# A change to a kernel

A Trainium2 kernel in raw Bass. Each change is traced through the code before it is run; then its result is given, and at the end why.

## The inputs

From the reference program:

~~~python
D_MODEL = 1024
BATCH = 1
SEQ = 512
DEPTH = 1
GRID_W = 64
CTX_LEN = 256
FF_HALF = 2816
F_GROUPS = 4
F_GROUP_DIM = 128
F_WIDTH = F_GROUPS * F_GROUP_DIM
M_HEADS = 4
M_HEAD_DIM = 256
M_WIDTH = M_HEADS * M_HEAD_DIM
CONV_K = 3
CHUNK = 128
N_ADA = 9
EPS = 1e-6
COL_F = 0
COL_Q = COL_F + F_WIDTH
COL_K = COL_Q + M_WIDTH
COL_V = COL_K + M_WIDTH
COL_O = COL_V + M_WIDTH
COL_GATES = COL_O + M_WIDTH
COL_BR = COL_GATES + 4 * M_HEADS
IN_WIDTH = COL_BR + 2 * D_MODEL
DN_HEADS = 8
DN_HEAD_DIM = 128
DN_DIM = DN_HEADS * DN_HEAD_DIM
DN_CHUNK = 64
CONV_WIDTH = 4
SGU_GROUPS = 8
SGU_GROUP_DIM = 128
SGU_DIM = SGU_GROUPS * SGU_GROUP_DIM
SGU_CHUNK = 128
N_GROUPS = 4
EXPERTS_PER_GROUP = 4
N_EXPERTS = N_GROUPS * EXPERTS_PER_GROUP
TOP_K_IN_GROUP = 2
EXPERT_FF = 256
DEEPNORM_ALPHA = (2.0 * DEPTH) ** 0.25
DEEPNORM_BETA = (8.0 * DEPTH) ** -0.25
LN_EPS = 1e-5
NORM_EPS = 1e-6
PROJ_SIZES = (3 * DN_DIM, DN_DIM, DN_HEADS, DN_HEADS, 2 * SGU_DIM, D_MODEL, D_MODEL)
def setup_inputs(seed=0):
    out = dict(first_inputs(seed))
    for name, value in second_inputs(seed + 1).items():
        if name != "x":
            out[name + "_2"] = value
    return out
def setup_inputs(seed=0):
    import zlib
    import numpy as np
    out = dict(_drawn_inputs(seed))
    spreads = {}
    factors = {'conv_b': 36.957,
     'head_g': 2.782,
     'sgu_ln_g_2': 5.486,
     'sgu_ln_b_2': 30.532,
     'router_group_b_2': 6.702,
     'router_expert_b_2': 29.398,
     'ln2_b_2': 2.851,
     'dn_norm_g_2': 2.803,
     'spatial_b_2': 2.76}
    for name, (base, spread) in spreads.items():
        noise = np.random.default_rng([zlib.crc32(name.encode()), seed]).standard_normal(out[name].shape)
        drawn = base * np.exp(spread * noise) if base else spread * noise
        out[name] = __import__('jax').numpy.asarray(drawn.astype(out[name].dtype))
    for name, factor in factors.items():
        out[name] = (out[name] * factor).astype(out[name].dtype)
    return out
~~~

## The kernel

This version passes the check below. Parts that the changes do not touch are left out, as marked.

~~~python
import contextlib
import numpy as np
import concourse.bass as bass
from concourse import mybir
F32 = mybir.dt.float32
F32R = mybir.dt.float32r
ALU = mybir.AluOpType
ACT = mybir.ActivationFunctionType
ds = bass.ds
P = 128
D = 1024
KT = D // P
T = 512
TC = 256
W = T + TC
FFH = 2816
HTILES = FFH // P // 2
ADA = 9
MH = 4
DH = 256
NCH = T // P
NCC = TC // P
DNH = 8
# ... lines 24 to 40 left out
TMP = CONST + 4608
MAIN = TMP + 5 * W * 4 + 1024
# ... lines 43 to 47 left out
PARAM_AT = {}
_at = 0
for _n, _s in PARAM_SIZES:
    PARAM_AT[_n] = _at
# ... lines 52 to 59 left out
START = {}
_at = 0
for _n, _s, _f in STREAM:
    START[_n] = (_at, _at + _s)
# ... lines 64 to 95 left out
def one_block(e):
    with e.nc.Block() as block:
        e.block, e.open_stages = block, []
        yield
    e.block = None
    for stage in e.open_stages:
        stage.close()
def slots(eng, a, b, body, straight=False):
    at = 0
# ... lines 105 to 163 left out
        at = (n * kt + k) * P
# ... lines 165 to 178 left out
        bank = e.bank[2 * p + t // 2] if t < NCH else e.bank[4 + p]
# ... lines 180 to 201 left out
        self.used, self.parted, self.turned, self.mixed, self.chain = (
            self.st.sem(n) for n in ("used", "parted", "turned", "mixed", "chain"))
# ... lines 204 to 217 left out
        at = PARAM_AT["b_ada"] + 2 * n0
# ... lines 219 to 222 left out
        e, V = self.e, self.e.nc.vector
# ... lines 224 to 241 left out
    def pe(self, pe, i):
        if i > 1:
            pe.wait_ge(self.parted, PER_STEP * (i - 1))
            for r in range(PER_STEP):
                n = PER_STEP * (i - 2) + r
                last = self.turn(self.e.bank[7][:, SLOT + 4 * r:SLOT + 4 * r + 4], self.part[n % 4])
            last.then_inc(self.turned, 1)
        if i <= self.steps:
            for r in range(PER_STEP):
                pe.wait_ge(self.landed[r], 16 * i)
                if i > 1 and r == PER_STEP - 1:
                    pe.wait_ge(self.mixed, i - 1)
                self.product(self.out(r), self.ring[r]).then_inc(self.used, 1)
# ... lines 255 to 270 left out
class FirstNorm:
    def __init__(self, e, uh, ul):
        self.e, self.uh, self.ul = e, uh, ul
# ... lines 274 to 279 left out
        self.acc, self.rstd = st.sb("acc", [P, W], TMP + 2 * W * 4), st.sb("rstd", [P, W], TMP + 4 * W * 4)
# ... lines 281 to 303 left out
    def pe(self, pe):
        nc, e = self.e.nc, self.e
        def turn(out, r0, r1):
            pe.wait_ge(self.parted, r1)
            for r in range(r0, r1):
                last = e.cond.turn(out[:, 4 * (r - r0):4 * (r - r0) + 4], self.part[r])
            return last
        pe.wait_ge(self.silu, 2)
        pe.wait_ge(self.params_in, 48)
        for r in range(EARLY):
            pe.wait_ge(self.landed[r], 16)
            e.cond.product(self.out[r], self.ada[r]).then_inc(self.used, 1)
            if r == 0:
                pe.wait_ge(self.summed, KT)
                for c, s in parts_of(W):
                    last = nc.tensor.matmul(e.bank[6 + s][:, 0:c.stop - c.start], e.mean_ones[:, :], self.acc[:, c],
                                            start=True, stop=True)
                last.then_inc(self.mean_ready, 1)
            if r in (3, 5, 7):
                turn(e.bank[5][:, 4 * (r - 3):4 * (r - 1)], r - 3, r - 1)
            if r == 7:
                turn(e.bank[5][:, 24:32], 6, 8).then_inc(self.turned, 1)
        turn(e.bank[7][:, 0:4], 8, 9).then_inc(self.turned, 1)
    def act(self, act):
# ... lines 328 to 340 left out
        for k in range(KT):
            act.wait_ge(self.x_in[2 * k // KT], 16)
            if k >= 2:
                act.wait_ge(self.summed, k - 1)
# ... lines 345 to 354 left out
        for k in range(KT):
            act.wait_ge(self.scaled, k + 1)
            if k >= 4:
                act.wait_ge(self.lo_ready, k - 3)
# ... lines 359 to 363 left out
            nc.scalar.activation(self.uh[:, k, :], self.t[k % 4][:, :], ACT.Copy).then_inc(self.hi_ready, 1)
# ... lines 365 to 367 left out
    def dve(self, dve):
        nc, e = self.e.nc, self.e
        V = nc.vector
# ... lines 371 to 380 left out
        for k in range(KT):
            dve.wait_ge(self.squared, k + 1)
            if k == 0:
                V.tensor_copy(self.acc[:, :], self.sq[0][:, :]).then_inc(self.summed, 1)
            else:
                dve.wait_ge(self.summed, k)
                V.tensor_tensor(self.acc[:, :], self.acc[:, :], self.sq[k % 2][:, :], ALU.add).then_inc(self.summed, 1)
        dve.wait_ge(self.std_ready, 1)
        V.reciprocal(self.rstd[:, :], self.acc[:, :]).then_inc(self.rstd_ready, 1)
# ... lines 390 to 397 left out
        for k in range(KT):
            dve.wait_ge(self.hi_ready, k + 1)
            V.tensor_tensor(self.ul[:, k, :], self.t[k % 4][:, :], self.uh[:, k, :].bitcast(F32), ALU.subtract
                            ).then_inc(self.lo_ready, 1)
# ... lines 402 to 406 left out
class RunningSum:
    def __init__(self, e, st, w, squares):
# ... lines 409 to 412 left out
        self.acc = st.sb("run_acc", [P, w], TMP + 4 * W * 4)
        self.summed = st.sem("run_summed")
    def dve_start(self, dve):
        self.e.nc.vector.memset(self.acc[:, :], 0.0).then_inc(self.summed, 1)
# ... lines 417 to 420 left out
    def dve(self, dve, y, i, p, g):
# ... lines 422 to 425 left out
        dve.wait_ge(self.summed, i + 1)
        self.e.nc.vector.tensor_tensor(self.acc[:, :], self.acc[:, :], self.sq[p][:, :] if self.squares else y, ALU.add
                                       ).then_inc(self.summed, 1)
class NormFront:
# ... lines 430 to 435 stand in the diff
            self.normed, self.hi_ready, self.lo_ready, self.kept, self.stored = (self.st.sem(n) for n in (
                "mean_ready", "std_ready", "rstd_ready", "scaled", "added", "squared", "sq_summed", "normed",
                "hi_ready", "lo_ready", "kept", "stored"))
    def r(self, n, s):
        if self.rstd is not None:
            return self.rstd[:, slice(T, W) if s else slice(0, T)]
        bank = self.e.bank[(4, 6)[n] + s]
# ... lines 443 to 452 left out
                sp.wait_ge(self.added, KT)
            sp.dma_start(self.store, self.y[:, :, 0:T]).then_inc(self.stored, 16)
            sp.wait_ge(self.stored, 16)
    def pe(self, pe):
# ... lines 457 to 462 stand in the diff
        if self.pre is not None:
            pe.wait_ge(self.std_ready, 1)
            for k in range(KT):
                pe.wait_ge(self.squared, k + 1)
                for c, s in parts_of(self.w):
                    last = nc.tensor.matmul(self.r(1, s), e.mean_ones[:, :], self.sq[k % 2][:, c], start=k == 0,
                                            stop=k == KT - 1)
                last.then_inc(self.sq_summed, 1)
    def act(self, act):
# ... lines 472 to 476 left out
        if self.post is not None:
            act.wait_ge(self.mean_ready, 1)
            root(0)
            for k in range(KT):
                act.wait_ge(self.added, k + 1)
                if self.pre is None:
                    nc.scalar.activation(self.uh[:, k, :], self.t(k, 0), ACT.Copy)
# ... lines 484 to 498 left out
    def dve(self, dve):
# ... lines 500 to 511 left out
        if self.post is not None:
# ... lines 513 to 515 left out
            for k in range(KT):
                if k + 1 < KT:
                    if k:
                        dve.wait_ge(self.added, k)
                    if self.pre is None and k >= 3:
                        dve.wait_ge(self.lo_ready, k - 2)
# ... lines 522 to 533 left out
        if self.pre is not None:
            scale(0, e.gs, self.pre, self.normed, 1)
            for k in range(KT):
                if k + 1 < KT:
                    if k + 1 >= self.ring:
                        dve.wait_ge(self.lo_ready, k + 2 - self.ring)
                    scale(k + 1, e.gs, self.pre, self.normed, 1)
                dve.wait_ge(self.hi_ready, k + 1)
                for c, s in parts_of(self.w):
                    last = nc.vector.scalar_tensor_tensor(self.ul[:, k, c], self.t(k, s, 1),
                                                          e.mods[:, 3 * self.pre * KT + k, s:s + 1],
                                                          self.uh[:, k, c].bitcast(F32), ALU.add, ALU.subtract)
                last.then_inc(self.lo_ready, 1)
    def lo_of_out(self, dve, k):
        dve.wait_ge(self.kept, k + 1)
        self.e.nc.vector.tensor_tensor(self.ul[:, k, :], self.t(k, 0), self.uh[:, k, :].bitcast(F32), ALU.subtract
                                       ).then_inc(self.lo_ready, 1)
def tile_at(t, i):
    return t[:, i, :] if isinstance(i, int) else t[:, ds(i, 1), :].rearrange("p a w -> p (a w)")
def ffn(e, name, up, down, w, htiles, uh, ul, y, hid_at, front=None, late_load=None, cond=None):
    st = Stage(e, name)
    nc = e.nc
    hh = st.sb("hh", [P, htiles, w], hid_at, F32R)
    hl = st.sb("hl", [P, htiles, w], hid_at + htiles * w * 4, F32R)
    sil = [st.sb(f"sil{r}", [P, w], TMP + r * W * 4) for r in range(2)]
# ... lines 559 to 564 stand in the diff
    with block_of(e) as block:
        @block.sync
        def _(sp):
            if front is not None:
# ... lines 569 to 587 left out
        def _(pe):
            if front is not None:
                front.pe(pe)
            for half in range(2):
                def up_slot(nm, i, p, g, ih, gh, ready=None):
                    pe_slot_begin(e, pe, g)
                    pe_feature_major(e, p, KT, 2, uh, ul, ctx, ready=ready).then_inc(e.slot_done, 1)
                g0, g1 = START[f"{up}{half}"]
                if front is not None and half == 0:
                    slots(pe, g0, g0 + 1, lambda *s: up_slot(*s, ready=lambda k: pe.wait_ge(front.lo_ready, k + 1)))
# ... lines 598 to 610 left out
                slots(pe, d0, d0 + 1, lambda *s: down_slot(*s, ready=lambda k: pe.wait_ge(lo_ready, htiles * half + k + 1)))
# ... lines 612 to 637 left out
        def _(dve):
# ... lines 639 to 643 left out
            for half in range(2):
                def mul_slot(nm, i, p, g, ih, gh):
# ... lines 646 to 653 left out
                    nc.vector.tensor_tensor(tile_at(hl, i), v[p][:, :], tile_at(hh, i).bitcast(F32), ALU.subtract
                                            ).then_inc(lo_ready, 1)
# ... lines 656 to 688 left out
        self.straight = straight
        self.seg, self.pe_body, self.act_body, self.dve_body, self.ready = seg, pe_body, act_body, dve_body, ready
        self.act_start, self.dve_start, self.sp_start, self.sp_end, self.stages = (
            act_start, dve_start, sp_start, sp_end, stages)
# ... lines 693 to 703 left out
        def body(nm, i, p, g, ih, gh, ready=None):
# ... lines 705 to 723 left out
def products(e, runs):
    sp_span, pool_span = feed_ahead(e, START[runs[-1].seg][1])
    with block_of(e) as block:
        @block.sync
        def _(sp):
            products_sp(e, sp, runs, sp_span)
            for r in runs:
                if r.sp_end is not None:
                    r.sp_end(sp)
        @block.gpsimd
        def _(pool):
            feed_pool(e, pool, pool_span)
        @block.tensor
        def _(pe):
            products_pe(e, pe, runs)
        @block.scalar
        def _(act):
            products_act(e, act, runs)
        @block.vector
        def _(dve):
            products_dve(e, dve, runs)
    for r in runs:
        for st in r.stages:
            st.close()
def project_1(e, uh, ul, K, Q, V, XF, bias_tok, front, rows):
# ... lines 749 to 754 left out
    GR = rows.GR
# ... lines 756 to 760 left out
    with block_of(e) as block:
# ... lines 762 to 774 left out
        def _(pe):
            front.pe(pe)
            def fm(ntile, ctx, ready=None):
                def body(nm, i, p, g, ih, gh):
                    pe_slot_begin(e, pe, g)
                    pe_feature_major(e, p, KT, ntile, uh, ul, ctx, ready=ready).then_inc(e.slot_done, 1)
                return body
            def tm(ctx):
                def body(nm, i, p, g, ih, gh):
                    pe_slot_begin(e, pe, g)
                    pe_token_major(e, p, 256, uh, ul, ctx).then_inc(e.slot_done, 1)
                return body
            slots(pe, *START["gates"], fm(1, True, ready=lambda k: pe.wait_ge(front.lo_ready, k + 1)))
# ... lines 788 to 888 left out
GRID = 64
FQ = GRID // 2 + 1
FH = T // GRID * FQ
class Fourier:
    def __init__(self, e, XF, yh, yl, at, c_at, uh, ul):
        self.e, self.st, self.XF, self.yh, self.yl, self.uh, self.ul = e, Stage(e, "four"), XF, yh, yl, uh, ul
        sb = self.st.sb
        self.dft_t, self.dft_c = sb("dft_t", [P, 2, NCH, FH], at), sb("dft_c", [P, 3, P], c_at)
        self.AB = sb("ab", [P, 2, 4, FH], at + 16384)
        self.y = [sb(f"y{r}", [P, T], TMP + r * T * 4) for r in range(2)]
        self.const_in, self.ab_psum, self.ab_ready, self.y_psum, self.y_part, self.hi_ready, self.lo_ready, self.u_in = (
            self.st.sem(n) for n in ("const_in", "ab_psum", "ab_ready", "y_psum", "y_part", "hi_ready", "lo_ready",
                                     "u_in"))
        self.dft_in = [self.st.sem(f"dft_in{s}") for s in range(2)]
    def sp_tables(self, sp):
        d = self.e.dram
        for s in range(2):
            sp.dma_start(self.dft_t[:, s, :, :], d["dft_t"][:, s]).then_inc(self.dft_in[s], 16)
        sp.dma_start(self.dft_c[:, :, :], d["dft_c"]).then_inc(self.const_in, 16)
    def sp_reload(self, sp):
        d = self.e.dram
# ... lines 910 to 916 stand in the diff
            pe.wait_ge(self.dft_in[s], 16)
            if n >= 2:
                pe.wait_ge(self.ab_ready, n - 1)
            for t in range(NCH):
                last = nc.tensor.matmul(e.bank[n % 2][:, 0:FH], self.XF[:, t, gc * P:(gc + 1) * P],
                                        self.dft_t[:, s, t, :], start=t == 0, stop=t == NCH - 1)
# ... lines 923 to 937 stand in the diff
        nc, e = self.e.nc, self.e
        for n in range(8):
            act.wait_ge(self.ab_psum, n + 1)
            nc.scalar.activation(self.AB[:, n // 4, n % 4, :], e.bank[n % 2][:, 0:FH], ACT.Copy
                                 ).then_inc(self.ab_ready, 1)
        for gc in range(4):
            act.wait_ge(self.y_part, 3 * gc + 3)
            nc.scalar.activation(self.yh[:, gc, :], self.y[gc % 2][:, :], ACT.Copy).then_inc(self.hi_ready, 1)
    def dve(self, dve):
        nc, e = self.e.nc, self.e
# ... lines 948 to 954 stand in the diff
                                  mirror[:, T - FH - 1:FQ - 3:-1].rearrange("p (r q) -> p r q", q=FQ - 2)
                                  ).then_inc(self.y_part, 1)
            dve.wait_ge(self.y_part, 3 * gc + 3)
            dve.wait_ge(self.hi_ready, gc + 1)
            nc.vector.tensor_tensor(self.yl[:, gc, :], self.y[gc % 2][:, :], self.yh[:, gc, :].bitcast(F32), ALU.subtract
                                    ).then_inc(self.lo_ready, 1)
STEPS = [[(T + P * j, None) for j in range(NCC)] + [(P * j, j) for j in range(NCH)],
         [(T + P * j, None) for j in reversed(range(NCC))] + [(P * j, j) for j in reversed(range(NCH))]]
class ScanRows:
    def __init__(self, e, GR, LF, B, RM, ZERO, MP, GC, AE):
        self.e, self.st = e, Stage(e, "rows")
        self.GR, self.LF, self.B, self.RM, self.ZERO, self.MP, self.GC, self.AE = GR, LF, B, RM, ZERO, MP, GC, AE
# ... lines 967 to 973 left out
    def act_gates(self, act):
        nc, R = self.e.nc, 36
        act.wait_ge(self.pre_ready, 1)
        nc.scalar.activation(self.B[:, :], self.LF[:, :], ACT.Abs).then_inc(self.abs_ready, 1)
        act.wait_ge(self.abs_ready, 1)
        nc.scalar.activation(self.RM[:, :], self.B[:, :], ACT.Exp, scale=-1.0).then_inc(self.exp_ready, 1)
        act.wait_ge(self.exp_ready, 1)
        nc.scalar.activation(self.B[:, :], self.RM[:, :], ACT.Ln, bias=self.e.one_col[0:R, 0:1]).then_inc(self.ln_ready, 1)
# ... lines 982 to 985 left out
    def dve_gates(self, dve):
        nc, R, link = self.e.nc, 36, self.link
        nc.vector.tensor_copy(self.LF[:, :], self.GR[64:64 + R, :]).then_inc(self.pre_ready, 1)
        nc.vector.memset(self.ZERO[:, :], 0.0)
        link(dve, nc.vector.memset(self.MP[:, :], 0.0))
    def dve_sums(self, dve):
        nc, R, link = self.e.nc, 36, self.link
        GR, LF, B, RM, ZERO = self.GR, self.LF, self.B, self.RM, self.ZERO
# ... lines 994 to 1004 left out
    def dve_step(self, dve, j):
        nc, link, walk = self.e.nc, self.link, self.walk
        GR, LF, B, RM, MP = self.GR, self.LF, self.B, self.RM, self.MP
# ... lines 1008 to 1018 left out
    def dve_rows(self, dve):
        B, RM = self.B, self.RM
        self.e.nc.vector.scalar_tensor_tensor(B[:, :], B[:, :], -1.0, RM[:, :], ALU.mult, ALU.subtract
                                              ).then_inc(self.rows_ready, 1)
    def pe(self, pe):
        e, R, n = self.e, 36, NCH + NCC
        pe.wait_ge(self.rows_ready, 1)
        for m, (rows, bank, at) in enumerate(((self.LF, 6, 0), (self.B, 6, n * R), (self.GR, 7, 0))):
            for c in range(n):
                last = e.nc.tensor.matmul(e.bank[bank][:, at + c * R:at + (c + 1) * R], rows[0:R, c * P:(c + 1) * P],
                                          e.ident[0:R, 0:R], start=True, stop=True)
        last.then_inc(self.col_psum, 1)
    def act_columns(self, act):
        act.wait_ge(self.col_psum, 1)
        n = (NCH + NCC) * 36
        self.e.nc.scalar.activation(self.AE[:, :], self.e.bank[6][:, 0:2 * n], ACT.Exp).then_inc(self.col_ready, 1)
# ... lines 1035 to 1038 left out
def scan(e, Q, K, V, C, S, HT, RM, LF, GC, AE, DEC, SEL, MASK, tnum_at, four):
# ... lines 1040 to 1044 left out
    NG = len(groups)
    lat = [j >= NCC for j, _ in groups]
    upd = [j < NC - 1 for j, _ in groups]
    fresh = [j < NCC + NCH // 2 for j, _ in groups]
    count = lambda what, g: sum(what[:g])
    first = [lat[g] and fresh[g] for g in range(NG)]
    again = [lat[g] and not fresh[g] for g in range(NG)]
# ... lines 1052 to 1056 left out
    sel_in, zeroed, dec_psum, dec_ready, turned, kept, bc_done, w1_done, wm_done, sw_done, kw_done, num_done, inter_done, aged, upd_done,         c_done, t_done, rd_done, h_first, h_scaled, h_again, chain = (
# ... lines 1058 to 1071 left out
    with block_of(e) as block:
        @block.sync
        def _(sp):
            sp.dma_start(SEL[:, :], e.dram["sel"]).then_inc(sel_in, 16)
            sp.dma_start(MASK[:, :], e.dram["scan_mask"]).then_inc(sel_in, 16)
            sp.wait_ge(sel_in, 32)
            sp.wait_ge(kept, len(turns))
            sp.wait_ge(kw_done, count(upd, NG))
            four.sp_tables(sp)
            sp.wait_ge(inter_done, MH * count(lat, NG))
            sp.wait_ge(h_again, count(again, NG))
            four.sp_reload(sp)
        @block.tensor
        def _(pe):
# ... lines 1086 to 1107 left out
            def unit(g, h):
# ... lines 1109 to 1111 left out
                if lat[g]:
                    n = MH * count(lat, g) + h
                    inter, intra = e.bank[2 + n % 2][:, 0:NV], e.bank[4 + n % 2][:, 0:NV]
                    pe.wait_ge(c_done, 2 * (MH * count(upd, g - 2) + h + 1))
                    if n >= 2:
                        pe.wait_ge(aged, n - 1)
                        pe.wait_ge(t_done, n - 1)
# ... lines 1119 to 1121 left out
                    pe.wait_ge(sw_done, count(lat, g) + 1)
# ... lines 1123 to 1138 left out
            for d in range(2):
                for h in range(MH):
                    last = nc.tensor.matmul(e.bank[6 + d][:, h * NC:(h + 1) * NC], SEL[32 * d:32 * d + MH, h * P:(h + 1) * P],
                                            LF[32 * d:32 * d + MH, (0 if d else P - 1)::P], start=True, stop=True)
            last.then_inc(dec_psum, 1)
            for g in range(NG):
                if g + 1 < NG:
                    spread(g + 1)
                for n in turns_of(g):
                    turn(n)
                if g == count([not x for x in lat], NG):
                    pe.wait_ge(kept, len(turns))
                for h in range(MH):
# ... lines 1152 to 1158 stand in the diff
                kind, c, m = turns[n]
                act.wait_ge(turned, n + 1)
                out = S[:, c, :, :] if kind == "s" else K[:, 4 * m:4 * m + 4, c * P:(c + 1) * P]
                nc.scalar.activation(out, e.bank[2 + n % 4][:, :].rearrange("p (m c) -> p m c", c=P), ACT.Copy,
                                     scale=DH ** -0.5).then_inc(kept, 1)
            def weigh(g):
                j, d, c, ch, end = where(g)
                act.wait_ge(w1_done, g + 1)
                if g:
                    act.wait_ge(kw_done, count(upd, g))
                if g and lat[g - 1]:
                    act.wait_ge(sw_done, count(lat, g))
# ... lines 1171 to 1181 left out
            def age(g, h):
# ... lines 1183 to 1186 left out
                if h == 0 and n >= 2:
                    act.wait_ge(h_first, count(first, g - 1))
                    if count(again, g - 1):
                        act.wait_ge(h_again, count(again, g - 1))
                nc.scalar.activation(TN[r][:, h, :], e.bank[2 + u % 2][:, 0:NV], ACT.Copy, scale=AE[:, at:at + 1]
                                     ).then_inc(aged, 1)
            def settle(g):
                j, d, c, ch, end = where(g)
                act.wait_ge(rd_done, count(lat, g) + 1)
# ... lines 1196 to 1221 left out
        def _(pool):
            for g in range(NG):
                if again[g]:
                    j, d, c, ch, end = where(g)
                    r = count(lat, g) % 2
                    pool.wait_ge(rd_done, count(lat, g) + 1)
                    pool.wait_ge(h_first, count(first, NG))
# ... lines 1229 to 1232 left out
                    pool.wait_ge(h_scaled, count(again, g) + 1)
                    hv = HT[:, ch, :].rearrange("p (h c) -> p h c", c=DH)
                    nc.gpsimd.tensor_tensor(hv, hv, TN[r][:, :, 0:DH], ALU.add).then_inc(h_again, 1)
        @block.vector
        def _(dve):
# ... lines 1238 to 1253 left out
            def score(g):
# ... lines 1255 to 1260 left out
                nc.vector.tensor_tensor(SW[n % 2][:, :, :], S[:, ch, :, :], WM[:, :, :], ALU.mult).then_inc(sw_done, 1)
            def unit(g, h):
                j, d, c, ch, end = where(g)
                cs = C[2 * h + d]
                if lat[g]:
# ... lines 1266 to 1270 left out
                    nc.vector.tensor_tensor(TN[r][:, h, :], TN[r][:, h, :], e.bank[4 + u % 2][:, 0:NV], ALU.add
                                            ).then_inc(t_done, 1)
                if upd[g]:
# ... lines 1274 to 1277 left out
                    else:
                        dve.wait_ge(c_done, 2 * (MH * count(upd, g - 2) + h + 1))
# ... lines 1280 to 1283 left out
            def settle(g):
                j, d, c, ch, end = where(g)
                n = count(lat, g)
                r = n % 2
                den, em = TN[r][:, :, DH], AE[:, NC * R + ch * R + 32 * d:NC * R + ch * R + 32 * d + MH]
                dve.wait_ge(t_done, MH * (n + 1))
# ... lines 1290 to 1292 left out
            for t in C[:-1]:
                nc.vector.memset(t[:, :, :], 0.0)
            link(nc.vector.memset(C[-1][:, :, :], 0.0))
            dve.wait_ge(sel_in, 32)
            shift(0)
            for g in range(NG):
                if g + 1 < NG:
                    shift(g + 1)
                for h in range(MH):
                    unit(g, h)
                    if h == 1 and g + 1 < NG and lat[g + 1]:
                        score(g + 1)
# ... lines 1305 to 1310 stand in the diff
    def __init__(self, e, name, x, heads, rstd, gain, gate, oh, ol, factor=None):
        self.e, self.st, self.heads, self.wide, self.factor = e, Stage(e, name), heads, D // heads, factor
        self.x, self.rstd, self.gain, self.gate, self.oh, self.ol = x, rstd, gain, gate, oh, ol
        self.stats = self.st.sb("stats", [P, NCH, heads, 6], TMP)
        self.mv = self.st.sb("mv", [P, NCH * heads, 2], TMP + 1024)
        self.ms, self.sd = (self.st.sb(n, [P, NCH * heads], TMP + 1280 + m * 128) for m, n in enumerate(("ms", "sd")))
        self.v = [self.st.sb(f"v{b}", [P, T], TMP + 1536 + b * T * 4) for b in range(2)]
        self.chain, self.ms_ready, self.sd_ready, self.scaled, self.turned, self.v_ready, self.hi_ready, self.lo_ready = (
            self.st.sem(n) for n in ("chain", "ms_ready", "sd_ready", "scaled", "turned", "v_ready", "hi_ready",
                                     "lo_ready"))
    def dve_norm(self, dve):
# ... lines 1322 to 1351 left out
    def act_norm(self, act):
# ... lines 1353 to 1355 left out
    def dve_start(self, dve):
        pass
    def pe(self, pe, i):
        e = self.e
        pe.wait_ge(self.scaled, 1)
        if i:
            pe.wait_ge(self.v_ready, 2 * i)
        for n in range(2):
            for c in range(NCH):
                cols = slice((2 * i + n) * P, (2 * i + n + 1) * P)
                last = e.nc.tensor.transpose(e.bank[6 + n][:, c * P:(c + 1) * P], self.x[:, c, cols], e.ident[:, :])
            last.then_inc(self.turned, 1)
# ... lines 1368 to 1371 left out
    def dve(self, dve, i):
        nc = self.e.nc
        if i:
            dve.wait_ge(self.lo_ready, 2 * i)
# ... lines 1376 to 1379 left out
        for n in range(2):
            dve.wait_ge(self.hi_ready, 2 * i + n + 1)
            nc.vector.tensor_tensor(tile2(self.ol, i, n), self.v[n][:, :], tile2(self.oh, i, n).bitcast(F32),
                                    ALU.subtract).then_inc(self.lo_ready, 1)
def column_of(e, at, i, n):
    return e.params[:, at + 2 * i + n:at + 2 * i + n + 1] if isinstance(i, int) else e.params[:, ds(at + n + 2 * i, 1)]
def tile2(t, i, n):
    return t[:, 2 * i + n, :] if isinstance(i, int) else t[:, ds(n + 2 * i, 1), :].rearrange("p a w -> p (a w)")
def product_act(e, seg, xh, xl, out, func, bias=None, norm=None, norm_ready=None, **more):
    def pe_body(pe, p, i, ready):
        return pe_feature_major(e, p, KT, 2, xh, xl, False, between=norm and (lambda: norm.pe(pe, i)), ready=ready)
    def act_body(act, i, p, g):
        if norm is not None:
            norm.act(act, i)
        act.wait_ge(e.slot_done, g + 1)
        for n in range(2):
            b = {} if bias is None else {"bias": column_of(e, PARAM_AT[bias], i, n)}
            last = e.nc.scalar.activation(tile2(out, i, n), e.bank[2 * p + n][:, :], func, **b)
        last.then_inc(e.acc_free, 1)
    def start(eng):
        eng.wait_ge(e.acc_free, norm_ready)
    def dve_start(dve):
        start(dve)
        norm.dve_start(dve)
    if norm is not None:
        more = dict(act_start=start, dve_start=dve_start, dve_body=lambda dve, i, p, g: norm.dve(dve, i),
                    stages=(norm.st,), **more)
    return Product(seg, pe_body, act_body, **more)
def product_gate(e, seg, kt, xh, xl, gate, ready=None):
    def dve_start(dve):
        dve.wait_ge(e.acc_free, START[seg][0])
    def dve_body(dve, i, p, g):
        dve.wait_ge(e.slot_done, g + 1)
        for n in range(2):
            t = tile2(gate, i, n)
            last = e.nc.vector.tensor_tensor(t, t, e.bank[2 * p + n][:, :], ALU.mult)
        last.then_inc(e.acc_free, 1)
    return Product(seg, lambda pe, p, i, ready: pe_feature_major(e, p, kt, 2, xh, xl, False, ready=ready),
                   dve_body=dve_body, dve_start=dve_start, ready=ready)
def product_gate_split(e, seg, xh, xl, gate, other, yh, yl, ready=None, pe_last=None, act_last=None):
    st = Stage(e, seg + "_s")
    nc = e.nc
    t_ready, v_ready, hi_ready = (st.sem(n) for n in ("t_ready", "v_ready", "hi_ready"))
    def dve_start(dve):
        dve.wait_ge(e.acc_free, START[seg][0])
    last_slot = START[seg][1] - START[seg][0] - 1
    def act_body(act, i, p, g):
        if act_last is not None and i == last_slot:
            act_last(act)
        act.wait_ge(v_ready, 1 + i)
        for n in range(2):
            last = nc.scalar.activation(tile2(yh, i, n), e.bank[2 * p + n][:, :], ACT.Copy)
        last.then_inc(hi_ready, 1)
    def dve_body(dve, i, p, g):
        dve.wait_ge(e.slot_done, g + 1)
        acc = [e.bank[2 * p + n][:, :] for n in range(2)]
        for n in range(2):
            last = nc.vector.tensor_tensor(acc[n], acc[n], tile2(gate, i, n), ALU.mult)
        last.then_inc(t_ready, 1)
        dve.wait_ge(t_ready, 1 + i)
        for n in range(2):
            last = nc.vector.tensor_tensor(acc[n], acc[n], tile2(other, i, n), ALU.add)
        last.then_inc(v_ready, 1)
        dve.wait_ge(hi_ready, 1 + i)
        for n in range(2):
            last = nc.vector.tensor_tensor(tile2(yl, i, n), acc[n], tile2(yh, i, n).bitcast(F32), ALU.subtract)
        last.then_inc(e.acc_free, 1)
    def pe_body(pe, p, i, ready):
        if pe_last is not None and i == last_slot:
            pe_last(pe)
        return pe_feature_major(e, p, KT, 2, xh, xl, False, ready=ready)
    run = Product(seg, pe_body, act_body=act_body, dve_body=dve_body, dve_start=dve_start, ready=ready, stages=(st,),
                  straight=pe_last is not None)
    return run, lambda eng, k: eng.wait_ge(e.acc_free, START[seg][0] + k // 2 + 1)
def product_out(e, seg, xh, xl, out, res, res_src, res_after, squares, ready):
    st = Stage(e, seg)
    res_in = st.sem("res_in")
    running = RunningSum(e, st, T, squares)
    def sp_start(sp):
        sp.wait_ge(e.slot_done, res_after)
        sp.dma_start(res[:, :, :], res_src).then_inc(res_in, 16)
    def sp_end(sp):
        sp.wait_ge(res_in, 16)
    def act_body(act, i, p, g):
        for n in range(2):
            running.act(act, tile2(out, i, n), 2 * i + n, n, g)
    def dve_start(dve):
        ready(dve, KT - 1)
        running.dve_start(dve)
        if not squares:
            dve.wait_ge(res_in, 16)
    def dve_body(dve, i, p, g):
        dve.wait_ge(e.slot_done, g + 1)
        for n in range(2):
            if squares:
                last = e.nc.vector.tensor_copy(tile2(out, i, n), e.bank[2 * p + n][:, :])
            else:
                last = e.nc.vector.scalar_tensor_tensor(tile2(out, i, n), tile2(res, i, n), ALPHA,
                                                        e.bank[2 * p + n][:, :], ALU.mult, ALU.add)
        last.then_inc(e.acc_free, 1)
        for n in range(2):
            running.dve(dve, tile2(out, i, n), 2 * i + n, n, g)
    return Product(seg, lambda pe, p, i, ready: pe_feature_major(e, p, KT, 2, xh, xl, False, ready=ready),
                   act_body=act_body, dve_body=dve_body, sp_start=sp_start, sp_end=sp_end, dve_start=dve_start,
                   ready=ready, stages=(st,)), running.acc
class DeltaRows:
    def __init__(self, e, GR, R, SEL, COL, GL, at):
        self.e, self.st, self.GR, self.R, self.SEL, self.COL, self.GL = e, Stage(e, "drows"), GR, R, SEL, COL, GL
# ... lines 1488 to 1559 left out
def project_delta(e, xh, xl, QF, KF, KT_, VT, GR, RQ, CN, CK, front, rows, at, R, SEL, COL, GL, LMASK, DMASK, areas, reload):
# ... lines 1561 to 1571 left out
    NS = g1 - g0
# ... lines 1573 to 1584 left out
    def half(n, units):
# ... lines 1586 to 1590 left out
    LM0, PB, KD, KBE, S, X1, XT1, QK1, QK2, N1, WT, VN = (
        halves(n, units) for n in ("lm0", "pb", "kd", "kbe", "s", "x1", "xt1", "qk1", "qk2", "n1", "wt", "vn"))
    N, X, XT, QK, LM = (N0, N1), (X0, X1), (XT0, XT1), (QK0, QK1, QK2), (LM0, LM1)
# ... lines 1594 to 1601 left out
    def four(buf):
# ... lines 1603 to 1618 left out
    with block_of(e) as block:
# ... lines 1620 to 1683 left out
        def _(pe):
# ... lines 1685 to 1825 left out
            for i in range(NS):
                slots(pe, g0 + i, g0 + i + 1, fm(2, between=(lambda: early_scores(i - NS + 2)) if i >= NS - 2 else None,
                                                half=half_done if i == NS - 1 else None))
# ... lines 1829 to 2181 left out
class Spatial:
# ... lines 2183 to 2189 left out
        self.ws_in, self.w_ready, self.mixed, self.t_ready, self.v_ready, self.hi_ready, self.lo_ready = (
            self.st.sem(n) for n in ("ws_in", "w_ready", "mixed", "t_ready", "v_ready", "hi_ready", "lo_ready"))
# ... lines 2192 to 2195 left out
    def dve_start(self, dve):
# ... lines 2197 to 2202 left out
    def pe(self, pe, i):
        pe.wait_ge(self.w_ready, 1)
        if i == 0:
            pe.wait_ge(*self.rows_ready)
        for n in range(2):
            g = 2 * i + n
            if i:
                pe.wait_ge(self.t_ready, g - 1)
            for c in range(NCH):
                last = self.e.nc.tensor.matmul(self.e.bank[6 + n][:, c * P:(c + 1) * P],
                                               self.VT[:, c, g * P:(g + 1) * P], self.wm[:, g, :],
                                               start=True, stop=True)
            last.then_inc(self.mixed, 1)
# ... lines 2216 to 2239 left out
class OutRows:
    def __init__(self, e, yh, yl, X, XR, LN1, at):
        self.e, self.st, self.yh, self.yl, self.ready = e, Stage(e, "late"), yh, yl, None
        self.X, self.XR, self.LN1 = X, XR, LN1
# ... lines 2244 to 2259 left out
        at = PARAM_AT["ln1_g"] + 2 * i + n
# ... lines 2261 to 2269 left out
    def pe_residual(self, pe, n):
        e, t, half = self.e, n // 2, n % 2
# ... lines 2272 to 2279 left out
    def act_residual(self, act, n):
        t, half = n // 2, n % 2
# ... lines 2282 to 2499 left out
        V = nc.vector
# ... lines 2501 to 2569 left out
        V, done = self.e.nc.vector, [0]
# ... lines 2571 to 2580 left out
def moe(e, lead, late):
# ... lines 2582 to 2619 left out
    def lo_ready(eng, s):
# ... lines 2621 to 2913 left out
def layout_inputs(i):
    g = {n: np.asarray(v) for n, v in i.items()}
    dram = {}
# ... lines 2917 to 2921 left out
    bxf, bq, bk, bv, bo, bgt, bgf, bgm = np.split(b_in, np.cumsum([512, 1024, 1024, 1024, 1024, 16, 1024]))
# ... lines 2923 to 2959 left out
        dram[n] = layout_stream(m, KT, 2)
# ... lines 2961 to 3011 left out
    e.nc, e.dram, e.cleared, e.block, e.open_stages = nc, dram, [], None, []
    e.split_upto, e.loaded_upto = 2, 2
    at = lambda n, shape, off, dt=F32: nc.alloc_sbuf_tensor_at(n, shape, dt, offset=off)
# ... lines 3015 to 3027 left out
    e.bank = [nc.alloc_psum_tensor(f"bank{b}", [P, 512], F32) for b in range(8)]
# ... lines 3029 to 3032 left out
def program(nc, dram):
    e = setup(nc, dram)
    uh = nc.alloc_sbuf_tensor_at("uh_a", [P, KT, W], F32R, offset=MAIN + 24576)
    ul = nc.alloc_sbuf_tensor_at("ul_a", [P, KT, W], F32R, offset=MAIN + 49152)
    n1 = FirstNorm(e, uh, ul)
    y = nc.alloc_sbuf_tensor_at("y_a", [P, KT, W], F32, offset=MAIN)
    xr = nc.alloc_sbuf_tensor_at("xr", [P, KT, W], F32, offset=MAIN + 24576)
    acc = ffn(e, "fa", "gu_a", "dn_a", W, HTILES, uh, ul, y, MAIN + 73728, front=n1, late_load=(xr, dram["x"]),
              cond=e.cond)
    at = lambda n, shape, off, dt=F32: nc.alloc_sbuf_tensor_at(n, shape, dt, offset=MAIN + off)
    uh, ul = at("uh_m", [P, KT, W], 24576, F32R), at("ul_m", [P, KT, W], 49152, F32R)
    n2 = NormFront(e, "n2", W, y, uh, ul, "gates", acc=acc, post=(0, xr), pre=1, store=dram["h1"])
    K, V, Q = at("K", [P, KT, W], 74752), at("V", [P, NCH + NCC, D + MH], 99328), at("Q", [P, KT, T], 124032)
    XF, bias_tok, GR = at("XF", [P, NCH, 512], 0), at("bias_tok", [P, D + 512], 8192), at("GR", [P, W], 14336)
    B, LF = at("B", [36, W], 20480), nc.alloc_sbuf_tensor_at("LF", [36, W], F32, offset=TMP + 4 * W * 4)
    RM, ZERO = at("RM", [36, W], 17408), nc.alloc_sbuf_tensor_at("ZERO", [36, P], F32, offset=TMP + 5 * W * 4)
    GC, DEC, MP = at("GC", [P, (NCH + NCC) * 36], 140416), at("DEC", [P, 2, 24], 141280), at("MP", [36, 8], 141504)
    AE = at("AE", [P, 2 * (NCH + NCC) * 36], 11264)
    rows = ScanRows(e, GR, LF, B, RM, ZERO, MP, GC, AE)
    project_1(e, uh, ul, K, Q, V, XF, bias_tok, n2, rows)
    SEL, MASK = at("SEL", [36, MH * P], 8192), at("MASK", [P, 2 * P], 10240)
    C = [at(f"C{n}", [P, 2, DH + 1], 24576 + n * 2080) for n in range(2 * MH)]
    S, HT = at("S", [P, NCH, MH, P], 41216), at("HT", [P, NCH, D], 58368)
# ... lines 3056 to 3076 stand in the diff
    acc = ffn(e, "fb", "gu_b", "dn_b", T, HTILES, uh, ul, Y2, MAIN + 32768, front=n3)
    xh, xl = at("xh", [P, KT, T], 0, F32R), at("xl", [P, KT, T], 16384, F32R)
    p3 = NormFront(e, "p3", T, Y2, xh, xl, "gates2", acc=acc, post=(2, Y1), store=dram["h1"])
    QF, KF = at("QF", [P, DNH, T], 32768), at("KF", [P, DNH, T], 49152)
    VT, KT_ = at("VTD", [P, NCH, DNH, P], 65536), at("KTD", [P, NCH, DNH, P], 81920)
# ... lines 3082 to 3086 left out
    rows = DeltaRows(e, GR2, R, SEL8, COL, GL, MAIN + 126976)
# ... lines 3088 to 3095 left out
    project_delta(e, xh, xl, QF, KF, KT_, VT, GR2, RQ, CN, CK, p3, rows, MAIN + 100352, R, SEL8, COL, GL, LMASK, DMASK,
                  (((MAIN + 98304, 5), (MAIN + 126976, 7)), ((MAIN, 16), (TMP, 8))), reload)
    xh, xl = xr, xrl
    Z, GD = at("Z", [P, KT, T], 32768), at("GD", [P, KT, T], 0)
    mh, ml = at("oh", [P, KT, T], 16384, F32R), at("ol", [P, KT, T], 98304, F32R)
    dg = PARAM_AT["dn_g"]
    OT = VT[:, :, :, :].rearrange("p c h f -> p c (h f)")
    def reloaded(eng, k):
        eng.wait_ge(back_in[k // 2], 32)
    with one_block(e):
        RS = at("RS2", [P, NCH * DNH], 126720)
        norm = TurnGate(e, "on", OT, DNH, RS, lambda i, n: e.params[:, dg:dg + 1], Z, mh, ml,
                        factor=RQ[:, :, :].rearrange("p c h -> p (c h)"))
        products(e, [product_act(e, "wz2", xh, xl, Z, ACT.Silu, sp_end=lambda sp: reloaded(sp, KT - 1),
                                 ready=reloaded, stages=(back,), act_start=norm.act_norm, dve_start=norm.dve_norm),
                     product_act(e, "wgd2", xh, xl, GD, ACT.Sigmoid, norm=norm, norm_ready=START["wz2"][1],
                                 straight=True),
                     product_gate(e, "w_dn", KT, mh, ml, GD,
                                  ready=lambda pe, k: pe.wait_ge(norm.lo_ready, k + 1))])
# ... lines 3115 to 3121 left out
        yh, yl = at("y2h", [P, KT, T], 49152, F32R), at("y2l", [P, KT, T], 0, F32R)
        X, XR, LN1 = at("X2", [P, NCH, D], 114944), at("XR2", [P, KT, T], 65536), at("LN1", [P, 2 * D], 106688)
        late = OutRows(e, yh, yl, X, XR, LN1, MAIN + 131328)
        mixed, late.ready = product_gate_split(e, "w_sgu", gh, gl, GS, GD, yh, yl,
                                               ready=lambda pe, k: pe.wait_ge(space.lo_ready, k + 1),
                                               pe_last=late.pe_first, act_last=late.act_first)
        moe(e, [product_act(e, "wgs2", xh, xl, GS, ACT.Sigmoid, norm=space, norm_ready=START["wgs2"][0],
                            straight=True), mixed], late)
# ... lines 3130 to 3134 left out
    dram = {n[:-5]: nc.dram_tensor(n, a.shape, F32, kind="ExternalInput").ap() for n, a in arrays.items()}
    for n, shape in INTERNAL:
        dram[n] = nc.dram_tensor(f"{n}_scratch", shape, F32, kind="Internal").ap()
# ... lines 3138 to 3141 left out
~~~

## The check

Each version is built for the chip and then run in the instruction-level simulator with its race detector on. The run must end, and the outputs must be finite and agree with the reference within bounds. A version can fail by a data race, a semaphore race, a deadlock, NaN or inf, wrong values, a read of memory that it has not written, or a refusal by the build. The simulator fills memory that was never written with NaN and refuses most reads of bytes that still belong to an earlier tile.

## Change 1, to the kernel above

~~~diff
--- before.py
+++ after.py
@@ -430,6 +430,7 @@
     def __init__(self, e, name, w, y, uh, ul, seg, acc=None, post=None, pre=None, rstd=None, store=None):
         self.e, self.st, self.w, self.y, self.uh, self.ul = e, Stage(e, name), w, y, uh, ul
         self.acc, self.post, self.pre, self.store, self.rstd = acc, post, pre, store, rstd
+        self.after = e.summed if e.block is not None else None
         self.sq = [self.st.sb(f"sq{r}", [P, w], TMP + (2 + r) * W * 4) for r in range(2)]
         self.ring, self.other = 2 if w == W else 4, 2 - 2 * (START[seg][0] % 2)
         self.mean_ready, self.std_ready, self.rstd_ready, self.scaled, self.added, self.squared, self.sq_summed, \
@@ -457,6 +458,8 @@
         nc, e = self.e.nc, self.e
         if self.post is None:
             return
+        if self.after is not None:
+            pe.wait_ge(*self.after)
         for c, s in parts_of(self.w):
             last = nc.tensor.matmul(self.r(0, s), e.mean_ones[:, :], self.acc[:, c], start=True, stop=True)
         last.then_inc(self.mean_ready, 1)
@@ -559,6 +562,7 @@
     v = [st.sb(f"v{r}", [P, w], TMP + (2 + r) * W * 4) for r in range(2)]
     silu_ready, hi_ready, lo_ready, loaded = (st.sem(n) for n in ("silu_ready", "hi_ready", "lo_ready", "loaded"))
     running = RunningSum(e, st, w, True)
+    e.summed = (running.summed, KT + 1)
     ctx = w == W
     a, b = START[f"{up}0"][0], START[f"{down}1"][1]
     sp_span, pool_span = feed_ahead(e, b)
@@ -910,7 +914,7 @@
         sp.dma_start(self.uh[:, :, :].bitcast(F32), d["uh_s"]).then_inc(self.u_in, 16)
         sp.dma_start(self.ul[:, :, :].bitcast(F32), d["ul_s"]).then_inc(self.u_in, 16)
         sp.wait_ge(self.u_in, 32)
-    def pe(self, pe):
+    def pe(self, pe, second_after):
         nc, e = self.e.nc, self.e
         for n in range(8):
             gc, s = n % 4, n // 4
@@ -923,15 +927,17 @@
             last.then_inc(self.ab_psum, 1)
         for gc in range(4):
             pe.wait_ge(self.const_in, 16)
+            if gc == 0:
+                pe.wait_ge(*second_after)
             pe.wait_ge(self.ab_ready, gc + 5)
             if gc >= 2:
                 pe.wait_ge(self.y_part, 3 * gc - 3)
             for s in range(2):
-                nc.tensor.matmul(e.bank[2 + gc % 2][:, 0:FH], self.dft_c[:, s, :], self.AB[:, s, gc, :],
+                nc.tensor.matmul(e.bank[4 + gc % 2][:, 0:FH], self.dft_c[:, s, :], self.AB[:, s, gc, :],
                                  start=s == 0, stop=s == 1)
             for s in range(2):
                 inner = self.AB[:, s, gc, :].rearrange("p (r q) -> p r q", q=FQ)[:, :, 1:FQ - 1]
-                last = nc.tensor.matmul(e.bank[2 + gc % 2][:, FH:T].rearrange("p (r q) -> p r q", q=FQ - 2),
+                last = nc.tensor.matmul(e.bank[4 + gc % 2][:, FH:T].rearrange("p (r q) -> p r q", q=FQ - 2),
                                         self.dft_c[:, 2 * s, :], inner, start=s == 0, stop=s == 1)
             last.then_inc(self.y_psum, 1)
     def act(self, act):
@@ -948,7 +954,7 @@
         for gc in range(4):
             dve.wait_ge(self.y_psum, gc + 1)
             rows = self.y[gc % 2][:, :].rearrange("p (r q) -> p r q", q=GRID)
-            half, mirror = e.bank[2 + gc % 2][:, 0:FH], e.bank[2 + gc % 2][:, FH:T]
+            half, mirror = e.bank[4 + gc % 2][:, 0:FH], e.bank[4 + gc % 2][:, FH:T]
             nc.vector.tensor_copy(rows[:, :, 0:FQ], half.rearrange("p (r q) -> p r q", q=FQ)).then_inc(self.y_part, 1)
             nc.vector.tensor_copy(rows[:, 0, FQ:GRID], mirror[:, FQ - 3::-1]).then_inc(self.y_part, 1)
             nc.vector.tensor_copy(rows[:, 1:T // GRID, FQ:GRID],
@@ -1152,7 +1158,7 @@
                     unit(g, h)
             pe.wait_ge(w1_done, NG)
             pe.wait_ge(aged, MH * count(lat, NG))
-            four.pe(pe)
+            four.pe(pe, (t_done, MH * count(lat, NG)))
         @block.scalar
         def _(act):
             def keep(n):
@@ -1305,6 +1311,7 @@
                 if lat[g]:
                     settle(g)
             four.dve(dve)
+            dve.wait_ge(h_again, count(again, NG))
     four.st.close()
     st.close()
 class TurnGate:
@@ -3056,21 +3063,23 @@
     uh, ul = at("uh_r", [P, KT, T], 24576, F32R), at("ul_r", [P, KT, T], 40960, F32R)
     yfh, yfl = at("yfh", [P, 4, T], 107520, F32R), at("yfl", [P, 4, T], 115712, F32R)
     four = Fourier(e, XF, yfh, yfl, MAIN + 74752, MAIN + 20480, uh, ul)
-    scan(e, Q, K, V, C, S, HT, RM, LF, GC, AE, DEC, SEL, MASK, MAIN + 49408, four)
-    O, GF, GM = at("O", [P, KT, T], 74752), at("GF", [P, KT, T], 91136), at("GM", [P, KT, T], 123904)
-    mh, ml = at("mh", [P, KT, T], 0, F32R), at("ml", [P, KT, T], 74752, F32R)
-    yh, yl = at("yh", [P, KT, T], 24576, F32R), at("yl", [P, KT, T], 40960, F32R)
-    Y1, XR = at("Y1", [P, KT, T], 91136), at("XR1", [P, KT, T], 107520)
-    RS = at("RS", [P, NCH * MH], 57344)
-    norm = TurnGate(e, "hn", HT, MH, RS, lambda i, n: column_of(e, PARAM_AT["head_g"], i, n), O, mh, ml)
-    mixed, mixed_ready = product_gate_split(e, "w_mproj", mh, ml, GM, GF, yh, yl,
-                                            ready=lambda pe, k: pe.wait_ge(norm.lo_ready, k + 1))
-    out, acc = product_out(e, "w_out", yh, yl, Y1, XR, dram["h1"], START["w_four"][1], True, mixed_ready)
-    products(e, [product_act(e, "wo", uh, ul, O, ACT.Sigmoid, "bo", act_start=norm.act_norm, dve_start=norm.dve_norm),
-                 product_act(e, "wgf", uh, ul, GF, ACT.Sigmoid, "bgf", norm=norm, norm_ready=START["wo"][1],
-                             straight=True),
-                 product_act(e, "wgm", uh, ul, GM, ACT.Sigmoid, "bgm"),
-                 product_gate(e, "w_four", 4, yfh, yfl, GF), mixed, out])
+    with one_block(e):
+        scan(e, Q, K, V, C, S, HT, RM, LF, GC, AE, DEC, SEL, MASK, MAIN + 49408, four)
+        O, GF, GM = at("O", [P, KT, T], 74752), at("GF", [P, KT, T], 91136), at("GM", [P, KT, T], 123904)
+        mh, ml = at("mh", [P, KT, T], 0, F32R), at("ml", [P, KT, T], 74752, F32R)
+        yh, yl = at("yh", [P, KT, T], 24576, F32R), at("yl", [P, KT, T], 40960, F32R)
+        Y1, XR = at("Y1", [P, KT, T], 91136), at("XR1", [P, KT, T], 107520)
+        RS = at("RS", [P, NCH * MH], 57344)
+        norm = TurnGate(e, "hn", HT, MH, RS, lambda i, n: column_of(e, PARAM_AT["head_g"], i, n), O, mh, ml)
+        mixed, mixed_ready = product_gate_split(e, "w_mproj", mh, ml, GM, GF, yh, yl,
+                                                ready=lambda pe, k: pe.wait_ge(norm.lo_ready, k + 1))
+        out, acc = product_out(e, "w_out", yh, yl, Y1, XR, dram["h1"], START["w_four"][1], True, mixed_ready)
+        products(e, [product_act(e, "wo", uh, ul, O, ACT.Sigmoid, "bo", act_start=norm.act_norm, dve_start=norm.dve_norm,
+                                 ready=lambda pe, k: pe.wait_ge(four.u_in, 32)),
+                     product_act(e, "wgf", uh, ul, GF, ACT.Sigmoid, "bgf", norm=norm, norm_ready=START["wo"][1],
+                                 straight=True),
+                     product_act(e, "wgm", uh, ul, GM, ACT.Sigmoid, "bgm"),
+                     product_gate(e, "w_four", 4, yfh, yfl, GF), mixed, out])
     uh, ul = at("uh_b", [P, KT, T], 0, F32R), at("ul_b", [P, KT, T], 16384, F32R)
     n3 = NormFront(e, "n3", T, Y1, uh, ul, "gu_b0", acc=acc, post=(1, XR), pre=2)
     Y2 = at("Y2", [P, KT, T], 107520)
~~~

### Trace

1. Hunks in order.
 - `NormFront.__init__`: new field `after`, either `e.summed` or None by `e.block`.
 - `NormFront.pe`: optional wait before the mean matmuls.
 - `ffn`: sets `e.summed = (running.summed, KT + 1)`.
 - `Fourier.pe`: new argument `second_after`, a wait at gc = 0, second-stage banks 2/3 become 4/5. `Fourier.dve` reads 4/5 likewise.
 - `scan`: passes `(t_done, MH * count(lat, NG))`; the vector queue ends with a wait on `h_again`.
 - `program`: `scan` and the following `products` go into one `one_block`; the "wo" product gets `ready` on `four.u_in`.

2. NormFront. Is `e.summed` defined, and does the wait ever apply? `setup` sets `e.block` to None, and `one_block` restores `e.block = None` after its yield. n2 is built after the first `ffn`, n3 after the new with-block has ended, p3 after the second `ffn`. No printed caller has an open block, so `after` is None and no wait is emitted. The hunk is inert there, and the old order stays.

3. Banks of the Fourier second stage. Who touched 4 and 5 before? In scan, `intra = e.bank[4 + n % 2]`, read by the vector `tensor_tensor(TN..., e.bank[4 + u % 2]...)` with `then_inc(t_done, 1)`. Also the turns use `e.bank[2 + n % 4]`, hence 2 to 5, read by the scalar engine under `kept`. The tensor queue waits `kept >= len(turns)` at the first latent group. There are 2*NCH = 8 latent groups (STEPS lists NCH per direction), 4 units each, so `t_done` ends at 32; the wait is `MH * count(lat, NG)` = 32, every increment. Thus the first write to bank 4 follows the last read of 4 and 5. For gc = 2, bank 4 again: `y_part >= 3`, all three copies of gc 0; gc = 3 waits for 6. Vector and tensor name the same bank, 4 + gc % 2. Closed.

4. Does `t_done` make a cycle? It is incremented in the vector queue's `unit`, before `four.dve`; of the tensor queue, the vector side needs only work issued before this wait, such as the intra products. At gc = 0 the tensor queue has already issued the eight AB products, whose readers are scalar. No cycle.

5. Now the boundary without a barrier: products write banks 2p and 2p+1, so 0 to 3, from wo's first slot. Banks 0/1 were last read by `activation(self.AB..., e.bank[n % 2])`, `ab_ready` up to 8; gc = 3 waits `gc + 5` = 8 on the tensor queue. Banks 2/3 were last read as `inter`, and the queue waits `aged >= 32` before `four.pe`. The vector engine may still be reading 4/5 for gc 2 and 3 while wo starts, but wo does not use those. This is what the move to 4/5 provides, and the PSUM collision rule of the Trainium skill (PSUM — Partial Sum Buffer) concerns equal bank and quadrant only.

6. Banks 6/7: `TurnGate.pe` writes `e.bank[6 + n]` after `scaled >= 1`. That increment belongs to the norm's vector work, queued after `four.dve` and all scan vector reads. Scalar reads of the decay bank precede scan's units through `dec_ready`; those lines are left out. The scalar part of the norm also has to supply the root before scaling, by `sd_ready`, which follows all of scan's scalar work.

7. Reload of uh/ul. `sp_reload` writes MAIN+24576 to 57344 and waits `u_in >= 32` on the sync queue only. Formerly the block end carried that to the tensor engine. Now `ready=lambda pe, k: pe.wait_ge(four.u_in, 32)` does; two DMAs of 16 each give exactly 32, so the full count means both landed. wgf and wgm come later on the same queue. The later product "wz2" uses the same keyword with `reloaded`, so `Product` takes it. wo slots precede everything else that reads uh, ul.

8. yfh and yfl: written by scalar and vector in Fourier, read by tensor in w_four, whose product has no `ready`. Is anything ordering it? wgf precedes w_four, and its `norm.pe` waits `scaled >= 1`. The vector instruction that raises it follows `four.dve`, which waited `hi_ready >= gc + 1` for the scalar half. The later waits on `v_ready` come after as well. Ordered.

9. HT. Scan's pool adds into HT with `h_again`; scalar writes the first passes. `norm.dve_norm` reads HT on the vector queue. The added `dve.wait_ge(h_again, count(again, NG))` covers every pool add, 4 groups; each pool pass waits `h_first, count(first, NG)`, so scalar writes are covered transitively. The pool waits on `rd_done`, which vector raises before its end, so no cycle.

10. RS lies at 57344 to 57408. TN has two tiles of 4*257*4 = 4112 bytes; if placed first at 49408 they reach at least 57632, so RS would overlap the second. The last reader of TN is the pool add, under the same `h_again` wait. The placement lines are left out, but the wait covers this case.

11. TMP. Fourier's y[0] and y[1] fill TMP to TMP+4096; the norm's stats, mv, ms, sd lie in TMP to 1536, v from 1536 to 5632. Scalar's last y reads are under `hi_ready` 4, awaited by vector; vector's own last read of y[0], at gc = 2, is covered by its `y_part` wait at gc = 3, whose copies come after it, and v, which reaches over y[1], is written after `turned`, which follows `scaled` from vector. Scalar's sd write comes after `ms_ready`. Closed.

12. Other overwritten areas: O (74752 to 91136) covers dft_t; GF (91136 to 107520) covers AB at 91136 to 99584 and part of V; GM covers Q. All their readers at the end are tensor matmuls, and scalar writes only after `slot_done` of a later matmul. K's scalar readers were covered by `kw_done` before the table DMA. mh at 0 to 16384 covers XF, SEL, MASK, AE; scalar writes it after `turned`, which follows `scaled` from vector, after all scan reads there. dft_c at 20480 is untouched. XR waits for w_four's `slot_done`.

13. Stages: `four.st.close()` now runs while the block is open. `one_block` closes `open_stages` at the end; the Stage code is left out, as is the semaphore total. The DN section uses a stage from outside, `back`, inside `one_block` in the same way.

14. Weighing: no fault found. The riskiest access is the tensor read of uh_r in the first wo slot, closed by `pe.wait_ge(four.u_in, 32)`; next the vector read of HT, closed by the `h_again` wait. Remaining doubt lies in omitted TMP buffers, bank users and stage handling. The forecast is that it will pass.

Verdict before the run: it passes the check (chance of passing: 82 in 100).

### Result

The version passed the check.

## Why change 1 passed

A near version failed with a data race:

~~~text
PsumBankConflict: PSUM bank conflict (core 0): PE WRITE(bank4) and the earlier DVE READ(bank4) both use PSUM bank 4, partitions 0-31, and nothing orders them: the earlier instruction is DVE instruction #582 and engine PE is only synchronized with DVE instructions through #581.
Prior Instruction I-6957 : DVE TensorTensor wait:S[scan_aged]>=31 out=[dt.float32@scan_tn1_5540_set+514:[[1028, 128], [1, 257]]] in=[dt.float32@scan_tn1_5540_set+514:[[1028, 128], [1, 257]], dt.float32@bank4_set:[[512, 128], [1, 257]]] op=AluOpType.add  update:S[scan_t_done]++1
[cut]
~~~

From that version to this one:

~~~diff
--- before.py
+++ after.py
@@ -915,5 +915,5 @@
         sp.dma_start(self.ul[:, :, :].bitcast(F32), d["ul_s"]).then_inc(self.u_in, 16)
         sp.wait_ge(self.u_in, 32)
-    def pe(self, pe):
+    def pe(self, pe, second_after):
         nc, e = self.e.nc, self.e
         for n in range(8):
@@ -928,4 +928,6 @@
         for gc in range(4):
             pe.wait_ge(self.const_in, 16)
+            if gc == 0:
+                pe.wait_ge(*second_after)
             pe.wait_ge(self.ab_ready, gc + 5)
             if gc >= 2:
@@ -1157,5 +1159,5 @@
             pe.wait_ge(w1_done, NG)
             pe.wait_ge(aged, MH * count(lat, NG))
-            four.pe(pe)
+            four.pe(pe, (t_done, MH * count(lat, NG)))
         @block.scalar
         def _(act):
@@ -1310,4 +1312,5 @@
                     settle(g)
             four.dve(dve)
+            dve.wait_ge(h_again, count(again, NG))
     four.st.close()
     st.close()
~~~

The easiest place to break is the first Fourier second-stage product, now written to `e.bank[4 + gc % 2]`. Scan's vector engine reads the same banks: `nc.vector.tensor_tensor(TN[r][:, h, :], TN[r][:, h, :], e.bank[4 + u % 2][:, 0:NV], ALU.add` with `.then_inc(t_done, 1)`. There are 8 latent groups of 4 heads, so `t_done` ends at 32.

The loop itself leaves the tail open. For its last product, n = 31, the tensor queue waits only `pe.wait_ge(t_done, n - 1)`, which is 30. The read for u = 30, of bank 4 + 30 % 2 = 4, raises `t_done` to 31. The later wait on `aged`, to 32, counts scalar reads of banks 2 and 3, so it protected the second stage only while that stage used those banks.

The near version lacked the wait. Its message names this pair: a DVE add from bank4, waiting `S[scan_aged]>=31` and updating `scan_t_done`, with PE synchronized only through the instruction before it. Here `pe.wait_ge(*second_after)` with `(t_done, MH * count(lat, NG))` requires all 32 reads before the first write. The count comes from the code and the missing order from the message; that two engines must not meet in one bank and quadrant is the Trainium skill's PSUM rule.

The trace in hindsight. The forecast was right. Step 3 decided it: it took the last readers of banks 4 and 5 and matched the wait of 32 to every `t_done` increment. Step 5 correctly gave `aged` to banks 2 and 3.

Several closings rested on left-out lines: the norm's vector work that raises `scaled` (steps 6 and 8), who raises `h_first` (step 9), the placement of TN (step 10), K's scalar readers and `kw_done` (step 12), and stage closing (step 13). The pass settles these for the simulator's checks only; it does not settle what the chip does. The trace named no second fault.

To carry over. When a stage is moved to other PSUM banks, find the last accesses of the new banks by other engines and check that the writer is ordered after them, for instance by a wait for their final count or for later compute work of the same engine, as with `scaled` in step 6; the wait that guarded the old banks, and an in-loop wait that lags by two, need not cover them.
